# A change to a kernel

A Trainium2 kernel in raw Bass. Each change is traced through the code before it is run; then its result is given, and at the end why.

## The inputs

From the reference program:

~~~python
D_MODEL = 2048
BATCH = 1
SEQ = 256
DEPTH = 2
N_EVEN = (DEPTH + 1) // 2
N_ODD = DEPTH // 2
HEAD_DIM = 128
FOX_HEADS = (D_MODEL // 2) // HEAD_DIM
RET_HEADS = (D_MODEL // 2) // HEAD_DIM
FOX_WIDTH = FOX_HEADS * HEAD_DIM
RET_WIDTH = RET_HEADS * HEAD_DIM
Q_BLOCK = 128
RET_CHUNK = 128
S5_WIDTH = D_MODEL // 2
S5_GROUP = 16
S5_GROUPS = S5_WIDTH // S5_GROUP
S5_STATE = 64
CONV_WIDTH = D_MODEL // 2
CONV_K = 3
MEM_LEN = 256
XA_HEADS = 4
XA_HEAD_DIM = 128
XA_WIDTH = XA_HEADS * XA_HEAD_DIM
D_FF = 4 * D_MODEL
EVEN_IN = 3 * FOX_WIDTH + FOX_HEADS + 4 * RET_WIDTH
ODD_IN = S5_WIDTH + 3 * CONV_WIDTH
MIX_OUT = FOX_WIDTH + RET_WIDTH
EPS = 1e-6
ROPE_BASE = 10000.0
kernel_name = 'hybrid_fox_retnet_s5_shortconv_trunk'
F32 = jnp.float32
~~~

The reference program's inputs, by name, type and shape:

~~~text
x: float32 [1, 256, 2048]
mem: float32 [1, 256, 2048]
norm_mix: float32 [2, 2048]
norm_xattn: float32 [2, 2048]
norm_mlp: float32 [2, 2048]
norm_mem: float32 [2048]
norm_final: float32 [2048]
ab_w_in: float32 [1, 2048, 7176]
ab_b_forget: float32 [1, 8]
ab_w_out: float32 [1, 2048, 2048]
cd_w_in: float32 [1, 2048, 4096]
s5_a_re: float32 [1, 64, 64]
s5_a_im: float32 [1, 64, 64]
s5_b_re: float32 [1, 64, 64, 16]
s5_b_im: float32 [1, 64, 64, 16]
s5_c_re: float32 [1, 64, 16, 64]
s5_c_im: float32 [1, 64, 16, 64]
s5_d: float32 [1, 64, 16]
s5_log_step: float32 [1, 64, 64]
s5_w_glu: float32 [1, 1024, 1024]
conv_w: float32 [1, 3, 1024]
cd_w_out: float32 [1, 2048, 2048]
xa_wq: float32 [2, 2048, 512]
xa_wkv: float32 [2, 2048, 1024]
xa_wo: float32 [2, 512, 2048]
mlp_w1: float32 [2, 2048, 8192]
mlp_w2: float32 [2, 8192, 2048]
~~~

## The kernel

This version passes the check below. Parts that the changes do not touch are left out, as marked.

~~~python
from contextlib import ExitStack
import concourse.bass as bass
import numpy as np
from concourse import mybir
F32 = mybir.dt.float32
F32R = mybir.dt.float32r
BF16 = mybir.dt.bfloat16
I32 = mybir.dt.int32
ACT = mybir.ActivationFunctionType
ALU = mybir.AluOpType
AX = mybir.AxisListType
P = 128
D = 2048
L = 256
TOK = L // P
NB = 512
# ... lines 17 to 24 left out
G, GC, ST = 64, 16, 64
Q = G // 2
T8 = 8
J = L // T8
GW = T8 * GC
# ... lines 30 to 50 left out
def plan(kind, order=(0, 1, 2, 3), kbase=0):
# ... lines 52 to 64 left out
def trunk(nc, x, mem, norm_mix, norm_xattn, norm_mlp, norm_mem, norm_final, ab_w_in, ab_b_forget,
# ... lines 66 to 69 left out
    with ctx:
        def sb(name, shape, dt=F32):
            return ctx.enter_context(nc.sbuf_tensor(name, shape, dt))
        def sem(name):
            return ctx.enter_context(nc.semaphore(name))
        h = sb("h", [P, TOK, D])
        xt = [sb(f"xt_{n}", [P, 16, L], F32R) for n in ("hi", "lo")]
        yt = [sb(f"yt_{n}", [P, 16, L], F32R) for n in ("hi", "lo")]
# ... lines 78 to 92 left out
        kvk = sb("kvk", [P, 4, L])
        kvv = sb("kvv", [P, TOK, NB])
        A_SIZE = 11200
        arena = sb("arena", [P, A_SIZE])
        def view(at, n, pattern=None, p=P, **sizes):
            assert at + n <= A_SIZE
            a = arena[0:p, at:at + n]
            return a.rearrange(pattern, **sizes) if pattern else a
# ... lines 101 to 104 left out
        s5b = view(4480, 1024, "p (r q c) -> p r q c", r=2, q=Q)
        s5c = view(5504, 1024, "p (r q c) -> p r q c", r=2, q=Q)
# ... lines 107 to 117 left out
        ksb = view(3200, 240, p=2 * 2 * GC)
        ets = view(3680, 512)
        cz = [view(at_, 576, "p (q r w) -> p q r w", q=2, r=2) for at_ in (7616, 10240)]
# ... lines 121 to 128 left out
        ro = view(7168, 1024, "p (t n) -> p t n", t=TOK)
        pr = view(8192, 1024, "p (b n) -> p b n", b=2)
        pT = view(9216, 1024, "p (b n) -> p b n", b=2)
        dec = view(10240, 768, "p (h n) -> p h n", h=2)
        stat = sb("stat", [P, 8, 6])
        mv = sb("mv", [P, 8, 2])
        kst_nat = view(10176, 1024, "p (t n) -> p t n", t=TOK)
        kst = view(10176, 1024)
        trit = sb("trit", [P, L])
        lgt = sb("lgt", [P, 4, TOK, 8])
# ... lines 139 to 158 stand in the diff
        a8 = sb("a8", [P, 2, T8, Q])
        onat = view(9408, 1024, "p (t n) -> p t n", t=TOK)
        dsk = view(5120, 1024)
        yy = view(0, 2048, "p (t n) -> p t n", t=TOK)
        uu = view(2048, 2048, "p (t n) -> p t n", t=TOK)
        sg = view(4096, 2048, "p (t n) -> p t n", t=TOK)
        gfin = view(6144, 2048)
        fin = view(2048, 4096, "p (t n) -> p t n", t=TOK)
        acc = ctx.enter_context(nc.psum_tensor("acc", [P, 4, NB], F32))
        tp = ctx.enter_context(nc.psum_tensor("tp", [P, 2, NB], F32))
        at = ctx.enter_context(nc.psum_tensor("at", [P, 2, NB], F32))
        et_d = nc.dram_tensor("et_d", [P, Q, 2, GW], F32, kind="Internal").ap()
        ca_d = nc.dram_tensor("ca_d", [P, Q, 2, 144], F32, kind="Internal").ap()
        k_d = nc.dram_tensor("k_d", [GC, G, 240], F32, kind="Internal").ap()
        u_d = nc.dram_tensor("u_d", [L, G * GC], F32, kind="Internal").ap()
# ... lines 174 to 180 stand in the diff
        half_used = sem("half_used")
        acc_free = [sem(f"acc_free{p}") for p in range(2)]
        tp_full = sem("tp_full")
        tp_free = [sem(f"tp_free{b}") for b in range(2)]
        at_full = sem("at_full")
        at_free = [sem(f"at_free{b}") for b in range(2)]
        hi_put = sem("hi_put")
        hid_ready = sem("hid_ready")
        ssq_ready = sem("ssq_ready")
        var_ready, sd_ready, rstd_ready = sem("var_ready"), sem("sd_ready"), sem("rstd_ready")
# ... lines 191 to 202 left out
        ff_hi, ff_split, ff_z, ff_log, ff_act = (sem(n) for n in ("ff_hi", "ff_split", "ff_z", "ff_log", "ff_act"))
        c_ready = sem("c_ready")
        t_out = sem("t_out")
        s5_par, s5_sin, s5_lam, s5_inv, s5_pw = (sem(n) for n in (
            "s5_par", "s5_sin", "s5_lam", "s5_inv", "s5_pw"))
        s5_re, s5_im = sem("s5_re"), sem("s5_im")
        s5_used = sem("s5_used")
        et_out, k_out = sem("et_out"), sem("k_out")
        ca_out = [sem(f"ca_out{b}") for b in range(2)]
        prep_done, tab_zero = sem("prep_done"), sem("tab_zero")
# ... lines 213 to 222 stand in the diff
        y_ready, ge_ready, sig_ready, ssm_ready = (sem(n) for n in ("y_ready", "ge_ready", "sig_ready", "ssm_ready"))
        hg_ready, fin_act = sem("hg_ready"), sem("fin_act")
        fin_ready, out_done = sem("fin_ready"), sem("out_done")
        par_of = {n: i for i, n in enumerate((
            "lre", "lim", "ls", "step", "k", "r", "e", "mag", "th", "ph", "sin", "cos",
            "t1", "t2", "t3", "t4"))}
        E_UNITS = [("rq", 0), ("rk", 0), ("rv", 0), ("rg", 0), ("rq", 1), ("rk", 1), ("rv", 1),
                   ("rg", 1), ("fq", 0), ("fk", 0), ("fv", 0), ("fq", 1), ("fk", 1), ("fv", 1)]
        FW = 1024
        E_COL = {"fq": 0, "fk": FW, "fv": 2 * FW, "rq": 3 * FW + 8, "rk": 4 * FW + 8,
                 "rv": 5 * FW + 8, "rg": 6 * FW + 8}
# ... lines 234 to 241 stand in the diff
        SCALE = float(HD) ** -0.5
        at_before_ret = 3
        at_before_rows = at_before_ret + 8 + 8 + 4
        at_before_tab = at_before_rows + 3
        at_before_x = at_before_tab + 2 * 16
        at_before_y = at_before_x + 8
        tp_before_u = 2 + 2 * (4 + 4 + 2 + 8 + 2) + 8 + 16 + 2 * 12 + 8 + 4 * CHUNKS
        OB = 4 + 14 + 4 + 2 + 4 + 6 * CHUNKS
        block = ctx.enter_context(nc.Block())
        def wait_freed(eng, p, back):
# ... lines 252 to 259 left out
        def table_parts(coef, power, q0, n):
            shape = [P, 2, n, GC]
            cr, ci = (coef[:, r, q0:q0 + 2, :].unsqueeze(2).to_broadcast(shape) for r in range(2))
            pr_, pi_ = (power[:, r, 0:n, q0:q0 + 2].rearrange("p i q -> p q i").unsqueeze(3).to_broadcast(shape)
# ... lines 264 to 275 left out
        def _(sp):
            p = Place()
            p.n = {"half": 0, "unit": 0}
            def slab(i, src, first=False):
                if not first:
                    sp.wait_ge(lo_ready, p.at("half", 2 * i + 2 - 8))
                sp.dma_start(raw[:, i], src.rearrange("(k p) n -> p k n", p=P)).then_inc(raw_landed[i], 16)
            def load(kind, w, cols, order=(0, 1, 2, 3), row0=0, first=False, hook=None):
                for i in range(RING):
                    if kind == "heads":
                        if not first:
                            sp.wait_ge(lo_ready, p.at("half", 2 * i + 2 - 8))
                        sp.dma_start(raw[:, i].rearrange("p a (b n) -> p (a b) n", b=2),
# ... lines 289 to 291 left out
                    if kind == "mixed" and i < 2:
                        if not first:
                            sp.wait_ge(lo_ready, p.at("half", 2 * i + 2 - 8))
                        for b in range(2):
                            sp.dma_start(raw[:, i, 2 * b:2 * b + 2], w[i * 256:(i + 1) * 256, b * NB:(b + 1) * NB]
# ... lines 297 to 313 left out
            def mlp(layer, apart=()):
# ... lines 315 to 322 left out
                with sp.Fori(0, trips) as r:
# ... lines 324 to 328 left out
            sp.dma_start(ident[:, :], eye).then_inc(cst["id"], 16)
            for r0, src in ((MIX, norm_mix), (XAT, norm_xattn), (MLP, norm_mlp)):
                sp.dma_start(grow[r0:r0 + 32, :], src.rearrange("l (k p) -> (l k) p", p=P)).then_inc(cst["grow"], 16)
            sp.dma_start(grow[MEM:MEM + 16, :], norm_mem.rearrange("(k p) -> k p", p=P)).then_inc(cst["grow"], 16)
            sp.dma_start(crow[0:24, :], conv_w[0].rearrange("s (k p) -> (s k) p", p=P)).then_inc(cst["grow"], 16)
            def load_mem(b):
                sp.dma_start(memt[:, :, b * NB:(b + 1) * NB], mem[0].rearrange("(t p) n -> p t n", p=P)[
# ... lines 336 to 338 left out
            for dst, src in ((mask[:, :], causal), (cs[:, :, :, :], rope.rearrange("p (a t n) -> p a t n", a=2, t=TOK)),
                             (bfor[:, :], ab_b_forget[0:1, :].to_broadcast([P, 8]))):
                sp.dma_start(dst, src).then_inc(cst["cst"], 16)
            for b in range(BLOCKS):
                sp.dma_start(h[:, :, b * NB:(b + 1) * NB], x[0].rearrange("(t p) n -> p t n", p=P)[
# ... lines 344 to 353 left out
            mlp(0, TAB_CHUNKS)
            def s5_loads(s):
                for k in (s - X8_T - 6, s - X8_T - 5):
                    if 0 <= k < 8:
                        b = k % 3
                        if k == 0:
                            sp.wait_ge(u_out, 96)
                            sp.wait_ge(et_out, 16 * 16)
                        if k >= 3:
                            sp.wait_ge(tp_full, tp_before_u + k - 2)
                        for g in range(2):
                            sp.dma_start(Ucb[b][:, g], uc_d.rearrange("(s q) (j i) c -> s j q (i c)", s=2, i=T8)[
                                g, :, 4 * k:4 * k + 4, :]).then_inc(uc_in[b], 16)
# ... lines 367 to 386 stand in the diff
            for o in range(2):
                load("pair", cd_w_out[0], [2 * o * NB, (2 * o + 1) * NB], row0=1024,
                     hook=lambda i, o=o: s5_loads(8 * (8 + o) + 2 * i))
            load("seq", s5_w_glu[0], [0, NB])
            load("pair", cd_w_out[0], [0, NB])
            sp.wait_ge(at_full, at_before_y + 16)
            sp.wait_ge(kv_out, 32)
            sp.dma_start(kvk[:, :, :], kv_d[0].rearrange("p (h n) -> p h n", h=4)).then_inc(kv_in, 16)
            sp.dma_start(kvv[:, :, :], kv_d[1].rearrange("p (t n) -> p t n", t=TOK)).then_inc(kv_in, 16)
# ... lines 396 to 399 left out
            for b in (0, 2, 1, 3):
                sp.wait_ge(*((fin_act, b + 1) if b < 2 else (fin_ready, b - 1)))
                sp.dma_start(out[0].rearrange("(t p) n -> p t n", p=P)[:, :, b * NB:(b + 1) * NB],
                             fin[:, :, b * NB:(b + 1) * NB]).then_inc(out_done, 16)
            sp.wait_ge(out_done, 16 * BLOCKS)
        @block.tensor
        def _(pe):
# ... lines 407 to 464 left out
            def close_at(last):
                last.then_inc(at_full, 1)
                p.bump("at")
            def mm(o, lhsT, rhs, start=True, stop=True):
                return pe.matmul(o, lhsT, rhs, start=start, stop=stop)
# ... lines 470 to 488 left out
            def s5_chunk(k):
# ... lines 490 to 499 left out
                for r in range(2):
                    for q in range(2):
                        last = mm(bank[2 * GC * q:2 * GC * (q + 1), 0:GW], eb[:, b, q, r, :],
                                  cz[b][:, q, r, 0:GW], r == 0, r == 1)
# ... lines 504 to 508 left out
            def s5_tables(t):
                if t == 0:
                    assert p.n["at"] == at_before_tab
                if t in CHUNK_T:
                    s5_chunk(CHUNK_T.index(t))
            for u in range(4):
# ... lines 515 to 523 left out
                unit("full", yt, y_tok, after)
            def forget_logits():
                pe.wait_ge(ff_split, 1)
                bank = open_at()
                for kt in range(16):
                    xh, xl = (v[:, kt, :] for v in xt)
                    mm(bank[:, 0:L], wffs[0][:, kt, :], xh, kt == 0, False)
                    mm(bank[:, 0:L], wffs[0][:, kt, :], xl, False, False)
                    last = mm(bank[:, 0:L], wffs[1][:, kt, :], xh, False, kt == 15)
# ... lines 533 to 540 left out
            def forget_sums():
# ... lines 542 to 544 left out
                mm(bank[0:8, 0:L], lgt[:, 0, 0, :], trit[:, :], True, False)
                close_at(mm(bank[0:8, P:L], lgt[:, 0, 1, :], trit[:, 0:P], False, True))
            decayed = {}
            def ret_scores(hh):
                bank = open_at()
                decayed[hh] = (p.n["at"] % 2, p.n["at"] // 2 + 1)
                mm(bank[:, 0:L], kT[:, hh, 0:P], qT[:, hh, :])
                close_at(mm(bank[:, L:L + P], kT[:, hh, P:L], qT[:, hh, P:L]))
            def ret_out(g, hh):
# ... lines 554 to 556 left out
                mm(bank[:, 0:P], pT[:, b, 0:P], vn[:, 0, hh * P:(hh + 1) * P])
                mm(bank[:, P:L], pT[:, b, P:L], vn[:, 0, hh * P:(hh + 1) * P], True, False)
                close_tp(mm(bank[:, P:L], pT[:, b, L:L + P], vn[:, 1, hh * P:(hh + 1) * P], False, True))
            def fox_scores(g, hh):
# ... lines 561 to 564 left out
                for t in range(TOK):
                    o = bank[:, t * P:t * P + (t + 1) * P]
                    n = (t + 1) * P
                    mm(o, qT[:, hh, t * P:(t + 1) * P], kT[:, hh, 0:n], True, False)
                    mm(o, c8[:, 0, t * P:(t + 1) * P], ident[0:8, hd:hd + 1].to_broadcast([8, n]), False, False)
                    mm(o, ident[0:8, hd:hd + 1].to_broadcast([8, P]), c8[:, 1, 0:n], False, False)
                    last = mm(bank[:, (2 * t) * P:(2 * t + 1) * P], ident[:, :], mask[:, :], False, True)
# ... lines 572 to 581 left out
            def fox_out(hh, token, kt):
# ... lines 583 to 585 left out
                mm(bank[:, 0:L], vn[:, 0, hh * P:(hh + 1) * P], pT[:, b, 0:L], True, False)
                y_tok[kt] = close_tp(mm(bank[:, P:L], vn[:, 1, hh * P:(hh + 1) * P], pT[:, b, L:L + P],
# ... lines 588 to 657 left out
            for n in range(BLOCKS):
                unit("full", yt, y_tok, lambda i, n=n: out_proj(n, i), order=OUT_ORDER)
# ... lines 660 to 681 left out
            def attention_and_out(layer, first_after):
                turned = {}
                b0 = p.n["block"]
                def scores(hh):
# ... lines 686 to 690 left out
                    mm(bank[:, 0:L], qT[:, hh, 0:P], kvk[:, hh, :])
                    close_at(mm(bank[:, L:2 * L], qT[:, hh, P:L], kvk[:, hh, :]))
# ... lines 693 to 701 left out
                def head_out(hh):
# ... lines 703 to 705 left out
                    mm(bank[:, 0:L], kvv[:, 0, hh * P:(hh + 1) * P], pT[:, b, 0:L], True, False)
                    y_tok[hh] = close_tp(mm(bank[:, 0:L], kvv[:, 1, hh * P:(hh + 1) * P],
# ... lines 708 to 739 left out
                unit("mixed", yt, y_tok, after)
# ... lines 741 to 745 left out
            def mlp(final, params=None, tables=None):
                apart = TAB_CHUNKS if tables else ()
# ... lines 748 to 752 left out
                def step(first, last, beside=None, t0=0):
# ... lines 754 to 766 left out
                    unit("pair", yt, y_tok, u_after(2))
# ... lines 768 to 772 left out
                    unit("pair", yt, y_tok, last_after if last and not final else u_after(3))
# ... lines 774 to 784 left out
            def s5_u(k):
                Uc = Ucb[k % 3]
                assert p.n["tp"] == tp_before_u + k, p.n["tp"]
                pe.wait_ge(uc_in[k % 3], 32 * (k // 3 + 1))
                bank = open_tp()
                for q in range(4):
                    for r in range(2):
                        last = pe.transpose(bank[:, (2 * q + r) * J:(2 * q + r + 1) * J],
                                            Uc[:, r, q, :], ident[0:J, 0:J])
# ... lines 794 to 799 stand in the diff
                for q in range(4):
                    for r in range(2):
# ... lines 802 to 823 stand in the diff
                    s5_x(t - X8_T - 2)
                if 0 <= t - X8_T < 8:
                    s5_u(t - X8_T)
                if 0 <= t - Y_T < 16:
                    s5_y(t - Y_T)
            def conv_steps(o, i):
                prev = O_UNITS[o - 1] if 0 < o <= 8 else None
                if prev and prev[0] == "gc" and i == 2:
                    wait_freed(pe, p, 1)
# ... lines 833 to 843 left out
            def conv_out(i):
                odd_after(9, i)
                if i in (4, 5):
                    b = i - 4
                    pe.wait_ge(ge_ready, b + 1)
                    transpose_block(yy[:, :, b * NB:(b + 1) * NB], x_tok, 4 * b)
# ... lines 850 to 852 left out
            unit("pair", yt, y_tok, lambda i: odd_after(8, i), kbase=8)
            unit("pair", yt, y_tok, conv_out, kbase=8)
            unit("seq", xt, x_tok, lambda i: gated(0) if i == 6 else None)
            unit("pair", yt, y_tok, lambda i: gated(1) if i == 1 else None)
# ... lines 857 to 861 left out
            unit("pair", yt, y_tok, last_out)
# ... lines 863 to 865 left out
        def _(act):
# ... lines 867 to 870 left out
            def link(ins):
                steps[0] += 1
                ins.then_inc(act_step, 1)
                act.wait_ge(act_step, steps[0])
# ... lines 875 to 933 left out
            def at_copy(copies):
                n = p.n["at"]
                act.wait_ge(at_full, n + 1)
# ... lines 937 to 946 left out
            hi_parts(yt, 0, MEM)
# ... lines 948 to 956 left out
            def s5_tables(t):
                if t - 4 not in CHUNK_T:
                    return
                k = CHUNK_T.index(t - 4)
# ... lines 961 to 970 left out
                at_copy(lambda bank: [(ksb[:, 112:240], bank[0:2 * 2 * GC, 0:GW])])
                n = p.n["at"]
                act.wait_ge(at_free[(n - 1) % 2], (n - 1) // 2 + 1)
                for q in range(2):
                    act.dma_start(k_d.rearrange("c (s k q) w -> k q s c w", s=2, q=2)[k, q],
                                  ksb[2 * GC * q:2 * GC * (q + 1), :]).then_inc(k_out, 16)
            for u in range(4):
                def slot(i, u=u):
                    if u == 0 and i in (1, 3, 5):
                        hi_parts(yt, 4 + 4 * (i // 2), MEM)
# ... lines 981 to 984 left out
                    if u and i == 3:
                        scaled(kvv if u == 2 else kst_nat, 0)
                    if u in (1, 3) and i == 5:
                        if u == 1:
                            copy_tp([(flat(kvk[:, 2 * b:2 * b + 2, :]), 2 * L) for b in range(2)])
# ... lines 990 to 1016 left out
            def hi_head(kt):
                act.wait_ge(tp_full, p.at("tp", 1))
                act.activation(yt[0][:, kt, :], tp[:, p.n["tp"] % 2, 0:L], ACT.Copy).then_inc(hi_put, 1)
# ... lines 1020 to 1035 left out
            def even_slots(e, i):
# ... lines 1037 to 1051 left out
                if e == 1 and i == 5:
                    act.wait_ge(ff_z, 1)
                    link(act.activation(lgt[:, 2], lgt[:, 1], ACT.Exp, scale=-1.0))
# ... lines 1055 to 1087 left out
                if two_back and two_back[0] == "rg" and i == 4:
                    hi_parts(yt, 8 + 4 * two_back[1])
# ... lines 1090 to 1165 left out
            def mlp(layer, row, next_row, final, params=None, tables=None):
                apart = TAB_CHUNKS if tables else ()
                trips = CHUNKS - 2 - len(apart)
                def step(first, last, beside=None, t0=0):
                    def slot_of(u):
                        def slot(i):
                            if beside:
                                beside(t0 + 8 * u + i)
                            if u in (1, 2):
                                if i == 3:
                                    scaled(nat, row, ACT.Relu)
                                if i == 5:
                                    hi_parts(yt, 4 * (u - 1))
# ... lines 1179 to 1209 left out
            attention_and_out(0, xq_first, MLP)
            mlp(0, 3, MIX + 16, False, s5_params, s5_tables)
            def s5_slots(t):
                k = t - 3 - X8_T
                if 0 <= k < 8:
                    act.wait_ge(tp_full, p.at("tp", 1))
                    b = p.n["tp"] % 2
                    act.activation(UT[:, :, 4 * k:4 * k + 4, :], tp[:, b, 0:2 * 4 * J].rearrange(
                        "p (q r j) -> p r q j", q=4, r=2), ACT.Copy).then_inc(tp_free[b], 1)
                    p.bump("tp")
# ... lines 1220 to 1240 stand in the diff
                    if i == 6:
                        root(4)
                prev = O_UNITS[o - 1] if 1 <= o <= 8 else None
                if prev and i == (2 if prev[0] == "gb" else 3):
                    if prev[0] == "u":
                        if prev[1]:
                            act.wait_ge(u_out, 48)
                        scaled(onat, 4)
                    elif prev[0] == "h":
                        scaled(hn, 4)
# ... lines 1251 to 1256 left out
                if prev and prev[0] == "gb" and i == 5:
                    for b in range(2):
                        act.wait_ge(gb_prod, 2 * prev[1] + b + 1)
                        act.activation(yt[0][:, 8 + 4 * prev[1] + 2 * b:8 + 4 * prev[1] + 2 * b + 2, :],
# ... lines 1261 to 1270 left out
            def conv_out_slots(i):
                odd_slots(9, i)
                if i == 4:
                    for b in range(2):
                        act.wait_ge(y_ready, b + 1)
                        act.activation(yy[:, :, b * NB:(b + 1) * NB], yy[:, :, b * NB:(b + 1) * NB],
# ... lines 1277 to 1287 left out
            def gate_slots(i):
                if i == 1:
                    hi_parts(yt, 0)
                if i == 2:
                    open_gate(1, parity(p, 1), 0)
                if i == 4:
                    hi_parts(yt, 4)
# ... lines 1295 to 1326 left out
        def _(dve):
# ... lines 1328 to 1330 left out
            def link(ins):
                steps[0] += 1
                ins.then_inc(dve_step, 1)
                dve.wait_ge(dve_step, steps[0])
# ... lines 1335 to 1369 left out
            def mean_square(m):
                dve.wait_ge(ssq_ready, 4 * (m + 1))
                link(dve.tensor_reduce(nrm[:, 2, 0:2], ssq[:, :, :], AX.X, ALU.add))
                dve.tensor_scalar(nrm[:, 0, 0:2], nrm[:, 2, 0:2], 1.0 / D, EPS, ALU.mult, ALU.add)\
                   .then_inc(var_ready, 1)
            def inverse_root(dst, w, count):
                dve.wait_ge(sd_ready, count)
                link(dve.reciprocal(nrm[:, 2, 0:w], nrm[:, 1, 0:w]))
                link(dve.tensor_tensor(nrm[:, 3, 0:w], nrm[:, 2, 0:w], nrm[:, 2, 0:w], ALU.mult))
                link(dve.tensor_tensor(nrm[:, 3, 0:w], nrm[:, 3, 0:w], nrm[:, 0, 0:w], ALU.mult))
                link(dve.tensor_scalar(nrm[:, 3, 0:w], nrm[:, 3, 0:w], -0.5, 1.5, ALU.mult, ALU.add))
# ... lines 1381 to 1386 left out
            lo_parts(yt, 0, MEM)
            def s5_params(t):
                if t == 0:
                    p.bump("at", 3)
                if t == SIN_T - 1:
                    dve.wait_ge(s5_lam, 1)
                    dve.reciprocal(par[:, par_of["t2"], :], par[:, par_of["t1"], :]).then_inc(s5_inv, 1)
            def re_tables(t):
                if t not in DVE_T:
                    return
                k = DVE_T.index(t)
# ... lines 1398 to 1401 left out
                if k >= 2:
                    dve.wait_ge(at_full, at_before_tab + 2 * (k - 1))
                    dve.wait_ge(ca_out[b], 16 * (k // 2))
                e = etab[:, b, :, 0, :].rearrange("p q (i c) -> p q i c", i=T8)
                br, bi, pbr, pbi = table_parts(s5b, pb, q0, T8)
                tv = vtmp3[:, 0:2 * GW].rearrange("p (q i c) -> p q i c", q=2, i=T8)
                cr, ci, pr_, pi_ = table_parts(s5c, pw, q0, 9)
                t1 = vtmp2.rearrange("p (q i c) -> p q i c", q=2, i=9)
                t2 = vtmp.rearrange("p (q i c) -> p q i c", q=2, i=9)
                dve.tensor_tensor(e, br, pbr, ALU.mult)
                dve.tensor_tensor(tv, bi, pbi, ALU.mult)
                dve.tensor_tensor(t1, cr, pr_, ALU.mult)
                link(dve.tensor_tensor(t2, ci, pi_, ALU.mult))
                dve.tensor_tensor(e, e, tv, ALU.subtract)
                link(dve.tensor_tensor(cz[b][:, :, 0, :].rearrange("p q (i c) -> p q i c", i=9), t1, t2, ALU.add))
                for s in range(2):
                    ln = slice(64 * s, 64 * s + 64)
                    last = dve.tensor_copy(eb[ln, b, :, 0, s * GC:(s + 1) * GC], e[ln, :, T8 - 1, :])
                last.then_inc(s5_re, 1)
            for u in range(4):
                def slot(i, u=u):
                    if u == 0 and i in (1, 3, 5):
                        lo_parts(yt, 4 + 4 * (i // 2), MEM)
# ... lines 1425 to 1433 left out
            def softmax_max(causal, scale=None, row=None, ahead=0):
                n, m = p.n["at"] + ahead, p.bump("sm") - 1
                dve.wait_ge(at_full, n + 1)
# ... lines 1437 to 1439 left out
                link(last)
# ... lines 1441 to 1446 left out
            def softmax_norm(causal, ahead=0):
                n, m = p.n["at"], p.n["sm"] - 1 - ahead
                dve.wait_ge(at_free[n % 2], n // 2 + 1)
                link(dve.reciprocal(smx[:, m % 2, 2, :], smx[:, m % 2, 1, :]))
# ... lines 1451 to 1456 left out
            def lo_head(kt, turned=1):
# ... lines 1458 to 1460 left out
                dve.tensor_tensor(yt[1][:, kt, :], tp[:, b, 0:L], yt[0][:, kt, :].bitcast(F32), ALU.subtract)\
# ... lines 1462 to 1473 left out
            def decay(g, hh):
                n = p.n["at"]
                dve.wait_ge(at_full, n + 1)
# ... lines 1477 to 1480 left out
            def ro_stats(hh):
# ... lines 1482 to 1486 left out
                if hh == 3:
                    link(last)
                    for k in range(8):
                        last = dve.bn_aggr(mv[:, k, :], stat[:, k, :])
                    link(last)
                    dve.tensor_scalar(nrm[:, 0, :], mv[:, :, 1], EPS, None, ALU.add).then_inc(var_ready, 1)
            def even_slots(e, i):
# ... lines 1494 to 1504 left out
                if e == 1 and i == 4:
                    p.bump("at")
                    n = p.n["at"]
                    dve.wait_ge(at_full, n + 1)
# ... lines 1509 to 1540 left out
                if two_back and two_back[0] == "rg" and i == 4:
                    lo_parts(yt, 8 + 4 * two_back[1])
# ... lines 1543 to 1568 left out
            def attention_and_out(layer, first, m, mlp_row):
                def query_slots(i):
                    first(i)
                    if i == 7:
# ... lines 1573 to 1575 left out
                        link(last)
# ... lines 1577 to 1598 left out
            def mlp(layer, m, next_row, final, params=None, tables=None):
                apart = TAB_CHUNKS if tables else ()
                trips = CHUNKS - 2 - len(apart)
                def step(first, last, beside=None, t0=0):
                    def slot_of(u):
                        def slot(i):
                            if u in (1, 2):
# ... lines 1606 to 1609 left out
                                if i == 5:
                                    lo_parts(yt, 4 * (u - 1))
# ... lines 1612 to 1656 left out
            def convolve(g):
                n = p.n["tp"]
                for b in range(2):
                    dve.wait_ge(tp_free[(n + b) % 2], (n + b) // 2 + 1)
                for s in range(3):
                    for k in range(4):
                        w = gain[:, 112 + (2 - s) * 8 + 4 * g + k:112 + (2 - s) * 8 + 4 * g + k + 1]
                        if s == 0:
                            last = dve.tensor_scalar(cv[:, k, :], zT[:, k, :], w, None, ALU.mult)
                        else:
                            last = dve.scalar_tensor_tensor(
                                out=cv[:, k, s:], in0=zT[:, k, 0:L - s], scalar=w, in1=cv[:, k, s:],
# ... lines 1669 to 1699 stand in the diff
                    link(last)
            def odd_slots(o, i):
                t = 8 * o + i
                if o == 0:
                    pair_slots(i, MIX + 16)
                    if i == 6:
                        mean_square(4)
                    if i == 7:
                        rms(4, root_count(4))
                prev = O_UNITS[o - 1] if 1 <= o <= 8 else None
# ... lines 1710 to 1715 left out
                            out=hn[:, tt, :], in0=acc[:, 2 * par_ + tt, :], scalar=rstd[:, 4, tt:tt + 1],
                            in1=hn[:, tt, :], op0=ALU.mult, op1=ALU.mult)
                    last.then_inc(acc_free[par_], 1)
                if prev and prev[0] == "gc" and i == 6:
                    convolve(prev[1])
                if prev and prev[0] == "gb" and i == 4:
                    n = p.n["tp"]
                    for b in range(2):
                        dve.wait_ge(tp_full, n + b + 1)
                        dve.tensor_tensor(cv[:, 2 * b:2 * b + 2, :], tp[:, (n + b) % 2, :].rearrange(
# ... lines 1726 to 1734 stand in the diff
                    scan(t - SCAN_T)
            for o in range(8):
                unit("full", lambda i, o=o: odd_slots(o, i))
            def conv_adds(i, n):
                if i in (1, 3):
                    add_block(n + i // 2, 2 - i // 2, -2 if i == 1 else 0)
            unit("pair", lambda i: odd_slots(8, i))
            def conv_out_slots(i):
# ... lines 1743 to 1749 stand in the diff
                        for t in range(TOK):
                            last = dve.tensor_tensor(uu[:, t, c], uu[:, t, c], dsk[:, c], ALU.mult)
                        link(last)
                        dve.tensor_tensor(yy[:, :, c], yy[:, :, c], uu[:, :, c], ALU.add).then_inc(y_ready, 1)
                if i == 7:
                    for b in range(2):
                        lo_parts(xt, 4 * b)
            unit("pair", conv_out_slots)
            def open_gate(b, block):
                c = slice(b * NB, (b + 1) * NB)
                dve.wait_ge(acc_free[block % 2], block // 2 + 1)
                dve.tensor_tensor(sg[:, :, c], sg[:, :, c], yy[:, :, c], ALU.mult).then_inc(ssm_ready, 1)
# ... lines 1762 to 1766 left out
            def gate_slots(i):
                if i == 1:
                    lo_parts(yt, 0)
                if i == 2:
                    open_gate(1, p.n["block"] - 1)
                if i == 4:
                    lo_parts(yt, 4)
# ... lines 1774 to 1807 left out
        def _(pool):
            steps = [0]
            def link(ins):
                steps[0] += 1
                ins.then_inc(pool_step, 1)
                pool.wait_ge(pool_step, steps[0])
            def tt(o, a, b, op):
                link(pool.tensor_tensor(o, a, b, op))
            def ts(o, a, s1, s2, op0, op1=None):
                if s2 is None:
                    link(pool.tensor_scalar(o, a, s1, None, op0))
                else:
                    link(pool.tensor_scalar(o, a, s1, s2, op0, op1))
# ... lines 1821 to 1833 left out
            def rotary(b):
# ... lines 1835 to 1837 left out
                t1, t2 = n4[:, :, :, 0:64], n4[:, :, :, 64:128]
                c, s = (cs[:, a].unsqueeze(2).to_broadcast([P, TOK, 4, 64]) for a in range(2))
                tt(rtmp[:, 0], t2, s, ALU.mult)
                tt(rtmp[:, 1], t1, s, ALU.mult)
                tt(r4[:, :, :, 0:64], t1, c, ALU.mult)
                tt(r4[:, :, :, 64:128], t2, c, ALU.mult)
# ... lines 1844 to 1848 left out
            def norm_and_gate(g):
# ... lines 1850 to 1852 left out
                tt(r3, r3, mv[:, :, 0:1].to_broadcast([P, 8, P]), ALU.subtract)
                tt(r3, r3, mv[:, :, 1:2].to_broadcast([P, 8, P]), ALU.mult)
# ... lines 1855 to 1886 left out
            def exp_into(o, v, tmp):
# ... lines 1888 to 1901 left out
                link(pool.tensor_copy(t.bitcast(I32), k))
# ... lines 1903 to 1925 left out
            pool.tensor_tensor(T["t1"], X[7], X[8], ALU.add).then_inc(s5_lam, 1)
# ... lines 1927 to 1938 left out
            tt(X[1], X[1], T["t2"], ALU.mult)
# ... lines 1940 to 1942 left out
            tt(X[2], X[2], T["t2"], ALU.mult)
            link(pool.tensor_copy(pb[:, 0, 7, :], X[1]))
            link(pool.tensor_copy(pb[:, 1, 7, :], X[2]))
            def times(o, v, re, im):
                tt(X[4], v[:, 0], re, ALU.mult)
                tt(X[5], v[:, 1], im, ALU.mult)
                tt(X[6], v[:, 0], im, ALU.mult)
                tt(X[7], v[:, 1], re, ALU.mult)
# ... lines 1951 to 1954 left out
            link(pool.memset(pw[:, 0, 0, :], 1.0))
            link(pool.memset(pw[:, 1, 0, :], 0.0))
            for k in range(1, 9):
                times(pw[:, :, k, :], pw[:, :, k - 1, :], a_re, a_im)
            for r in range(2):
                link(pool.tensor_copy(a8[:, r, 0, :], pw[:, r, 8, :]))
            for k in range(1, T8):
                times(a8[:, :, k, :], a8[:, :, k - 1, :], a8[:, 0, 0, :], a8[:, 1, 0, :])
            pool.tensor_scalar(pw[:, 1, :, :], pw[:, 1, :, :], -1.0, None, ALU.mult).then_inc(prep_done, 1)
            pool.wait_ge(prep_done, 1)
            for k in range(16):
                b, q0 = k % 2, 2 * k
                if k == 0:
                    link(pool.memset(ksb[:, 0:112], 0.0))
                    pool.memset(gtmp[:, 0:1], 0.0).then_inc(ksb_zero, 1)
                    pool.wait_ge(ksb_zero, 1)
                if k >= 2:
                    pool.wait_ge(at_full, at_before_tab + 2 * (k - 1))
                    pool.wait_ge(ca_out[b], 16 * (k // 2))
                e = etab[:, b, :, 1, :].rearrange("p q (i c) -> p q i c", i=T8)
                br, bi, pbr, pbi = table_parts(s5b, pb, q0, T8)
                tv = gtmp[:, 0:2 * GW].rearrange("p (q i c) -> p q i c", q=2, i=T8)
# ... lines 1977 to 1980 left out
                t1 = gtmp2.rearrange("p (q i c) -> p q i c", q=2, i=9)
                t2 = gtmp.rearrange("p (q i c) -> p q i c", q=2, i=9)
                tt(t1, cr, pi_, ALU.mult)
                tt(t2, ci, pr_, ALU.mult)
                for s in range(2):
                    ln = slice(64 * s, 64 * s + 64)
                    link(pool.tensor_copy(eb[ln, b, :, 1, s * GC:(s + 1) * GC], e[ln, :, T8 - 1, :]))
                last = pool.tensor_tensor(cz[b][:, :, 1, :].rearrange("p q (i c) -> p q i c", i=9), t1, t2,
                                          ALU.subtract)
                last.then_inc(s5_im, 1)
                pool.wait_ge(s5_im, k + 1)
            pool.wait_ge(k_out, 32 * 16)
            for i in range(T8):
# ... lines 1994 to 2011 stand in the diff
                .then_inc(cst["gf"], 16)
            pool.wait_ge(cst["gf"], 16)
            for b in range(2):
                wait_block(OB + 8 + 4 + 2 + 4 + 2 + 4 + 6 * CHUNKS - 4 + b)
                c = slice(b * NB, (b + 1) * NB)
                pool.tensor_tensor(fin[:, :, c], h[:, :, c], gfin[:, c].unsqueeze(1).to_broadcast([P, TOK, NB]),
                                   ALU.mult).then_inc(hg_ready, 1)
                pool.wait_ge(hg_ready, b + 1)
_INS = ["x", "mem", "norm_mix", "norm_xattn", "norm_mlp", "norm_mem", "norm_final", "ab_w_in", "ab_b_forget",
# ... lines 2021 to 2036 left out
def kernel(**inputs):
# ... lines 2038 to 2043 left out
    for name, a in given.items():
        arrays[f"in_{name}"] = a
        args.append(nc.dram_tensor(f"in_{name}", a.shape, mybir.dt.from_np(a.dtype), kind="ExternalInput").ap())
    args.append(nc.dram_tensor("out_0", (1, L, D), F32, kind="ExternalOutput").ap())
# ... lines 2048 to 2050 left out
~~~

## The check

Each version is built for the chip and then run in the instruction-level simulator with its race detector on. The run must end, and the outputs must be finite and agree with the reference within bounds. A version can fail by a data race, a semaphore race, a deadlock, NaN or inf, wrong values, a read of memory that it has not written, or a refusal by the build. The simulator fills memory that was never written with NaN and refuses most reads of bytes that still belong to an earlier tile.

## Change 1, to the kernel above

~~~diff
--- before.py
+++ after.py
@@ -139,20 +139,24 @@
         wff = view(0, 2048, "p (k n) -> p k n", k=16)
         wffs = [v[:, 0:8, :].rearrange("p k (a n) -> p (k a) n", n=P) for v in yt]
         zT8 = sb("zT8", [8, L])
-        UT = view(0, 2048, "p (r q j) -> p r q j", r=2, q=Q)
-        S = view(2048, 2048, "p (r q j) -> p r q j", r=2, q=Q)
-        Ucb = [view(4096, 1024, "p (r q w) -> p r q w", p=J, r=2, q=4),
+        CB = J // T8
+        UT0 = view(0, 2112, "p (r q j) -> p r q j", r=2, q=Q)
+        UT = UT0[:, :, :, 1:J + 1]
+        S = view(2112, 2048, "p (r j q) -> p r j q", r=2, q=Q)
+        Ucb = [view(4160, 1024, "p (r q w) -> p r q w", p=J, r=2, q=4),
                kvk[0:J].rearrange("p h n -> p (h n)").rearrange("p (r q w) -> p r q w", r=2, q=4)]
         Ucb.append(view(7360, 1024, "p (r q w) -> p r q w", p=J, r=2, q=4))
-        Yc = view(4096, 1024, "p (b i r n) -> p b i r n", p=J, b=2, i=T8, r=2)
-        ETb = [view(5120, 1024, "p (q r w) -> p q r w", q=4, r=2),
+        Yc = view(4160, 512, "p (b i n) -> p b i n", p=2 * J, b=2, i=T8)
+        ETb = [view(5184, 1024, "p (q r w) -> p q r w", q=4, r=2),
                kvv[:, :, :].rearrange("p t n -> p (t n)").rearrange("p (q r w) -> p q r w", q=4, r=2)]
         ETb.append(view(8384, 1024, "p (q r w) -> p q r w", q=4, r=2))
-        Tc = view(5120, 1024, "p (b s q w) -> p b s q w", b=2, s=2, q=2)
-        CAb = [t.rearrange("p (q r s w) -> p q r s w", q=2, r=2, s=2) for t in (
-            kvk[:, :, :].rearrange("p h n -> p (h n)"), kvv[:, :, :].rearrange("p t n -> p (t n)"))]
-        rc = [view(at_, 512, "p (r q i) -> p r q i", r=2, q=Q) for at_ in (4096, 4608)]
-        a8n = view(10432, 256, "p (k q) -> p k q", k=T8)
+        Tc = [t.rearrange("p (s q w) -> p s q w", s=2, q=2) for t in (
+            view(5184, 512), view(5696, 512), kvk[:, 0:2].rearrange("p h n -> p (h n)"),
+            kvk[:, 2:4].rearrange("p h n -> p (h n)"))]
+        CAb = [yt[n][:, 4 * b:4 * b + 4, :].rearrange("p k n -> p (k n)").bitcast(F32)
+               .rearrange("p (q r s w) -> p q r s w", q=2, r=2, s=2) for n in range(2) for b in range(2)]
+        rc = [view(at_, 512) for at_ in (4160, 4672)]
+        a8x = view(10432, 512, "p (r k q) -> p r k q", r=2, k=T8)
         hn = view(6336, 1024, "p (t n) -> p t n", t=TOK)
         zT = view(7360, 1024, "p (k n) -> p k n", k=4)
         cv = view(8384, 1024, "p (k n) -> p k n", k=4)
@@ -174,7 +178,7 @@
         uc_d = nc.dram_tensor("uc_d", [G, L, GC], F32, kind="Internal").ap()
         kv_d = nc.dram_tensor("kv_d", [2, P, 1024], F32, kind="Internal").ap()
         t_d = nc.dram_tensor("t_d", [P, G, GW], F32, kind="Internal").ap()
-        y_d = nc.dram_tensor("y_d", [L, G * GC], F32, kind="Internal").ap()
+        y_d = nc.dram_tensor("y_d", [2, L, Q * GC], F32, kind="Internal").ap()
         raw_landed = [sem(f"raw_landed{s}") for s in range(RING)]
         hi_ready = sem("hi_ready")
         lo_ready = sem("lo_ready")
@@ -213,10 +217,10 @@
         ksb_zero = sem("ksb_zero")
         u_out = sem("u_out")
         uc_in, et_in = ([sem(f"{n}{b}") for b in range(3)] for n in ("uc_in", "et_in"))
-        ca_in = [sem(f"ca_in{b}") for b in range(2)]
-        t_in = [sem(f"t_in{b}") for b in range(2)]
+        ca_in = [sem(f"ca_in{b}") for b in range(4)]
+        t_in = [sem(f"t_in{b}") for b in range(4)]
         ut_ready, x8_ready, scan_ready = sem("ut_ready"), sem("x8_ready"), sem("scan_ready")
-        scan_zero = sem("scan_zero")
+        ut_zero = sem("ut_zero")
         ca_zero = sem("ca_zero")
         y_out, y_in = [sem(f"y_out{b}") for b in range(2)], sem("y_in")
         z_ready, cv_ready, gb_prod = sem("z_ready"), sem("cv_ready"), sem("gb_prod")
@@ -234,8 +238,8 @@
         O_UNITS = [("u", 0), ("u", 1), ("h", 0), ("gc", 0), ("gb", 0), ("h", 1), ("gc", 1), ("gb", 1)]
         O_COL = {"u": 0, "h": 1024, "gb": 2048, "gc": 3072}
         OUT_ORDER = (2, 3, 0, 1)
-        TAB_CHUNKS = (5, 6)
-        DVE_T = [3 * k for k in range(16)]
+        TAB_CHUNKS = (4, 5, 6)
+        DVE_T = [6 * k for k in range(16)]
         CHUNK_T = [t + 2 for t in DVE_T]
         ROWS_T, SIN_T = 8, 29
         X8_T, SCAN_T, Y_T = 25, 39, 50
@@ -367,20 +371,20 @@
                         if k >= 3:
                             sp.wait_ge(at_full, at_before_x + k - 2)
                         sp.dma_start(ETb[b], et_d[:, 4 * k:4 * k + 4]).then_inc(et_in[b], 16)
-                for k in (s - Y_T - 6, s - Y_T - 5):
+                for k in (s - Y_T - 4, s - Y_T - 3):
                     if 0 <= k < 16:
-                        b = k % 2
+                        b = k % 4
                         if k == 0:
                             sp.wait_ge(t_out, 16 * T8)
                             for c in range(2):
                                 sp.wait_ge(ca_out[c], 16 * 8)
                             sp.wait_ge(ca_zero, 2)
-                        sp.wait_ge(at_full, at_before_y + max(k - 1, 0))
+                        sp.wait_ge(at_full, at_before_y + max(k - 3, 0))
                         for g in range(2):
                             ln = slice(64 * g, 64 * g + 64)
                             sp.dma_start(CAb[b][ln, :, :, g, :], ca_d[ln, 2 * k:2 * k + 2, :, GC:])\
                                 .then_inc(ca_in[b], 16)
-                        sp.dma_start(Tc[:, b], t_d.rearrange("p (s q) w -> p s q w", s=2)[
+                        sp.dma_start(Tc[b], t_d.rearrange("p (s q) w -> p s q w", s=2)[
                             :, :, 2 * k:2 * k + 2, :]).then_inc(t_in[b], 16)
             for o, (name, g) in enumerate(O_UNITS):
                 load("full", cd_w_in[0], [O_COL[name] + g * NB], hook=lambda i, o=o: s5_loads(8 * o + 2 * i))
@@ -794,6 +798,8 @@
                 u_tok[k] = close_tp(last)
             def s5_x(k):
                 wait_tp_read(pe, u_tok.pop(k))
+                if k == 0:
+                    pe.wait_ge(ut_zero, 1)
                 ETc = ETb[k % 3]
                 pe.wait_ge(et_in[k % 3], 16 * (k // 3 + 1))
                 bank = open_at()
@@ -802,22 +808,22 @@
                         for s in range(2):
                             ln = slice(64 * s, 64 * s + 64)
                             last = mm(bank[ln, (2 * q + r) * J:(2 * q + r + 1) * J], ETc[:, q, r, ln],
-                                      UT[:, s, 4 * k + q, :])
+                                      UT0[:, s, 4 * k + q, 0:J])
                 close_at(last)
             def s5_y(k):
-                b = k % 2
+                b = k % 4
                 if k == 0:
                     pe.wait_ge(scan_ready, 1)
-                pe.wait_ge(ca_in[b], 32 * (k // 2 + 1))
-                pe.wait_ge(t_in[b], 16 * (k // 2 + 1))
+                pe.wait_ge(ca_in[b], 32 * (k // 4 + 1))
+                pe.wait_ge(t_in[b], 16 * (k // 4 + 1))
                 bank = open_at()
                 assert p.n["at"] == at_before_y + k
                 parts = [(q, s, bank[J * (2 * q + s):J * (2 * q + s + 1), 0:GW]) for q in range(2) for s in range(2)]
                 for r in range(2):
                     for q, s, o in parts:
-                        mm(o, S[:, r, 2 * k + q, :], CAb[b][:, q, r, s, :], r == 0, False)
+                        mm(o, S[:, r, :, 2 * k + q], CAb[b][:, q, r, s, :], r == 0, False)
                 for q, s, o in parts:
-                    last = mm(o, UT[:, s, 2 * k + q, :], Tc[:, b, s, q, :], False, True)
+                    last = mm(o, UT[:, s, 2 * k + q, :], Tc[b][:, s, q, :], False, True)
                 close_at(last)
             def s5_steps(t):
                 if 0 <= t - X8_T - 2 < 8:
@@ -1220,21 +1226,21 @@
                 k = t - 5 - X8_T
                 if 0 <= k < 8:
                     at_copy(lambda bank: [
-                        (S[:, r, 4 * k:4 * k + 4, 1:J], bank[:, 0:8 * J].rearrange(
-                            "p (q r j) -> p r q j", q=4, r=2)[:, r, :, 0:J - 1]) for r in range(2)])
+                        (S[:, r, :, 4 * k:4 * k + 4].rearrange("p j q -> p q j"),
+                         bank[:, 0:8 * J].rearrange("p (q r j) -> p r q j", q=4, r=2)[:, r])
+                        for r in range(2)])
                 k = t - 3 - Y_T
                 if 0 <= k < 16:
                     b = k % 2
                     if k >= 2:
-                        act.wait_ge(y_out[b], 32 * (k // 2))
+                        act.wait_ge(y_out[b], 16 * (k // 2))
                     at_copy(lambda bank: [
-                        (Yc[:, b, :, s, q * GC:(q + 1) * GC], bank[J * (2 * q + s):J * (2 * q + s + 1), 0:GW]
-                         .rearrange("p (i c) -> p i c", i=T8)) for q in range(2) for s in range(2)])
+                        (Yc[:, b, :, q * GC:(q + 1) * GC], bank[2 * J * q:2 * J * (q + 1), 0:GW]
+                         .rearrange("p (i c) -> p i c", i=T8)) for q in range(2)])
                     n = p.n["at"] - 1
                     act.wait_ge(at_free[n % 2], n // 2 + 1)
-                    for s in range(2):
-                        act.dma_start(y_d.rearrange("(j i) (s n) -> s j i n", i=T8, s=2)[
-                            s, :, :, 2 * GC * k:2 * GC * (k + 1)], Yc[:, b, :, s, :]).then_inc(y_out[b], 16)
+                    act.dma_start(y_d.rearrange("s (j i) n -> (s j) i n", i=T8)[
+                        :, :, 2 * GC * k:2 * GC * (k + 1)], Yc[:, b]).then_inc(y_out[b], 16)
             def odd_slots(o, i):
                 if o == 0:
                     pair_slots(i, MIX + 16)
@@ -1669,31 +1675,32 @@
                                 op0=ALU.mult, op1=ALU.add)
                     link(last)
                 p.bump("tp", 2)
-            S5 = S.rearrange("p r q (c i) -> p r q c i", i=T8)
-            CB = J // T8
-            def advance(now, before, powers, less, n):
-                t1, t2 = (v[:, :, :, 0:n] for v in rc)
+            S5 = S.rearrange("p r (c i) q -> p r c i q", i=T8)
+            def advance(now, before, re, im, shape):
+                t1, t2 = (v[:, 0:2 * shape[0] * Q].rearrange("p (r n q) -> p r n q", r=2, q=Q) for v in rc)
+                dve.tensor_tensor(t1, before, re, ALU.mult)
                 for r in range(2):
-                    dve.tensor_tensor(t1[:, r], before(r), powers(0), ALU.mult)
-                dve.tensor_tensor(t2[:, 0], before(1), less, ALU.mult)
-                link(dve.tensor_tensor(t2[:, 1], before(0), powers(1), ALU.mult))
+                    last = dve.tensor_tensor(t2[:, r], before[:, 1 - r], im[:, r], ALU.mult)
+                link(last)
                 link(dve.tensor_tensor(t1, t1, t2, ALU.add))
                 return dve.tensor_tensor(now, now, t1, ALU.add)
             def scan(m):
                 if m == 0:
-                    link(dve.tensor_scalar(a8n, a8[:, 1], -1.0, None, ALU.mult))
-                    dve.wait_ge(scan_zero, 1)
+                    dve.tensor_scalar(a8x[:, 0], a8[:, 1], -1.0, None, ALU.mult)
+                    link(dve.tensor_copy(a8x[:, 1], a8[:, 1]))
                     for n in (at_before_x + 6, at_before_x + 7):
                         dve.wait_ge(at_free[n % 2], n // 2 + 1)
                 if m < T8 - 1:
                     i = m + 1
-                    last = advance(S5[:, :, :, :, i], lambda r: S5[:, r, :, :, i - 1],
-                                   lambda r: a8[:, r, 0, :].unsqueeze(2).to_broadcast([P, Q, CB]),
-                                   a8n[:, 0, :].unsqueeze(2).to_broadcast([P, Q, CB]), CB)
+                    wide = [P, 2, CB, Q]
+                    last = advance(S5[:, :, :, i, :], S5[:, :, :, i - 1, :],
+                                   a8[:, 0, 0, :].unsqueeze(1).unsqueeze(1).to_broadcast(wide),
+                                   a8x[:, :, 0, :].unsqueeze(2).to_broadcast(wide), (CB,))
                 else:
                     c = m - T8 + 2
-                    last = advance(S5[:, :, :, c, :], lambda r: S5[:, r, :, c - 1, T8 - 1:T8].to_broadcast([P, Q, T8]),
-                                   lambda r: a8[:, r].rearrange("p k q -> p q k"), a8n.rearrange("p k q -> p q k"), T8)
+                    wide = [P, 2, T8, Q]
+                    last = advance(S5[:, :, c], S5[:, :, c - 1, T8 - 1, :].unsqueeze(2).to_broadcast(wide),
+                                   a8[:, 0].unsqueeze(1).to_broadcast(wide), a8x, (T8,))
                 if m == T8 + CB - 3:
                     last.then_inc(scan_ready, 1)
                 else:
@@ -1726,9 +1733,6 @@
                             "p (k n) -> p k n", k=2), cv[:, 2 * b:2 * b + 2, :], ALU.mult).then_inc(gb_prod, 1)
                 if prev and prev[0] == "gb" and i == 5:
                     lo_parts(yt, 8 + 4 * prev[1], src=cv)
-                if t - X8_T - 13 in (0, 1):
-                    dve.wait_ge(at_full, at_before_y)
-                    dve.memset((kvk, kvv)[t - X8_T - 13][:, :, :], 0.0).then_inc(ca_zero, 1)
                 if 0 <= t - 3 - X8_T < 8:
                     p.bump("tp")
                 if 0 <= t - SCAN_T < T8 + CB - 2:
@@ -1743,7 +1747,7 @@
                 odd_slots(9, i)
                 conv_adds(i, 0)
                 if i == 4:
-                    dve.wait_ge(y_in, 32)
+                    dve.wait_ge(y_in, 48)
                     dve.wait_ge(cst["dsk"], 16)
                     for b in range(2):
                         c = slice(b * NB, (b + 1) * NB)
@@ -1994,18 +1998,23 @@
                 pool.dma_start(t_d[i * GC:(i + 1) * GC], k_d[:, :, 112 - GC * i:240 - GC * i]).then_inc(t_out, 16)
             for g in range(2):
                 wait_block(OB + g)
+                if g == 0:
+                    pool.memset(UT0[:, :, :, 0:1], 0.0).then_inc(ut_zero, 1)
                 pool.dma_start(u_d.rearrange("(t p) n -> p t n", p=P)[:, :, g * NB:(g + 1) * NB], onat)\
                     .then_inc(u_out, 16)
                 for t in range(TOK):
                     pool.dma_start(uc_d.rearrange("g (t p) c -> t p g c", t=TOK)[
                         t, :, g * Q:(g + 1) * Q, :], onat[:, t, :].rearrange("p (g c) -> p g c", c=GC))\
                         .then_inc(u_out, 16)
-            pool.memset(S[:, :, :, 0:1], 0.0).then_inc(scan_zero, 1)
+            for n in range(2):
+                pool.memset(yt[n][:, 0:8, :].bitcast(F32), 0.0).then_inc(ca_zero, 1)
             for b in range(2):
-                pool.wait_ge(y_out[b], 32 * 8)
+                pool.wait_ge(y_out[b], 16 * 8)
             pool.dma_start(dsk, s5_d[0].rearrange("(a g) c -> a (g c)", a=1).to_broadcast([P, G * GC]))\
                 .then_inc(cst["dsk"], 16)
-            pool.dma_start(yy, y_d.rearrange("(t p) n -> p t n", p=P)).then_inc(y_in, 16)
+            for s in range(2):
+                pool.dma_start(yy[:, :, s * NB:(s + 1) * NB], y_d[s].rearrange("(t p) n -> p t n", p=P))\
+                    .then_inc(y_in, 16)
             pool.dma_start(uu, u_d.rearrange("(t p) n -> p t n", p=P)).then_inc(y_in, 16)
             wait_block(OB + 8 + 4 + 2 + 4 + 2 + 4)
             pool.dma_start(gfin, norm_final.rearrange("(a n) -> a n", a=1).to_broadcast([P, D]))\
~~~

### Trace

1. Hunks in diff order.
- Views: `UT0` (33 columns per row) with `UT` inside it, `S` as (r, j, q), `Ucb`, `Yc`, `ETb`, `Tc` (four), `CAb` (four, in `yt`), `rc`, `a8x`.
- `y_d` becomes [2, L, 512].
- Semaphores: `ca_in` and `t_in` grow to four, `scan_zero` goes, `ut_zero` comes.
- Schedule: `TAB_CHUNKS = (4, 5, 6)`, `DVE_T = [6 * k ...]`.
- SP: Y loads use `k % 4`, two steps earlier.
- PE: `s5_x` waits `ut_zero` and reads `UT0[..., 0:J]`; `s5_y` uses four buffers.
- ACT: new `S` layout, merged `Yc` copies, one `y_d` store per k.
- DVE: scan rewritten, `ca_zero` memsets removed, `y_in` 48.
- Pool: memsets of `UT0` column 0 and `yt` tiles 0:8, `y_out` 128, `yy` loaded in two.

2. Sizes. `UT0` is 2*32*33 = 2112, at 0..2112. `S` is 2112..4160. `Ucb[0]` is 4160..5184, `ETb[0]` 5184..6208, `hn` starts at 6336. `Yc` is 2*8*32 = 512, at 4160..4672. `a8x` is 2*8*32 = 512, at 10432..10944, below 11200 and after `onat`, which ends at 10432. Every view fits.

3. Shifted input. Does `S` keep a zero first column? x reads `UT0[:, s, 4k+q, 0:J]`: element 0 is the Pool zero, element j is U(j-1). Output column 0 is therefore 0 and column j is the x of j-1, which is what the old copy into `1:J` produced. ACT writes all 32 columns. `pe.wait_ge(ut_zero, 1)` stands before the first read, and the ACT writes go to columns 1..32 only. Closed by that wait.

4. Is the early memset over 0..2112 safe against table data? Pool has passed `pool.wait_ge(k_out, 32 * 16)`, which follows PE's last table chunk, and the `s5_re`/`s5_im` producers behind it. `cz` lies at 7616 and 10240, outside. The views of lines 101 to 117 are partly left out. Nothing printed conflicts.

5. Scan algebra. `t1 = before * re`; `t2[r] = before[1-r] * im[r]` with `a8x[:,0] = -im` and `a8x[:,1] = +im`. The real part is S0*re - S1*im and the imaginary part S1*re + S0*im: right. m = 0 gives i = 1, m = 6 gives i = 7, m = 7 gives c = 1, m = 9 gives c = 3 and increments `scan_ready`. The carry reads `S5[:, :, c-1, 7, :]` broadcast over 8, matched with powers k = 0..7. Scratch is 2*4*32 = 256, then 2*8*32 = 512, within `rc`. Each operand has three free dims, as `S5[:, :, :, i, :]` needs. `link(last)` separates products from the sum. `rc` overlies `Ucb[0]`, but the two `at_free` waits on x 6 and x 7 follow all u reads. Closed.

6. Y buffers. k uses k%4: k = 4 waits `at_full` >= at_before_y + 1, which is y 0; k = 15 waits +12, which is y 11. Each wait covers the previous user. PE waits 32*(k//4+1) and 16*(k//4+1): k = 0 gives 32/16, k = 15 gives 128/64. Two CA DMAs and one T DMA per k agree. The k = 0 wait on at_before_y ends all x reads of `ETb[0]` and u reads of `kvk`.

7. Can SP stall against PE? At s = 54, k = 0 and 1. At s it waits at latest on y k-4 with k = s-53, hence PE step about s-7. Weight slabs up to about s-2 are already issued. PE y 0 at t = 50 needs SP at s = 54, whose slab wait reaches half 48 only. No cycle there.

8. `CAb` in `yt` tiles 0..7. The odd conv outputs write tiles 8..15 (`8 + 4 * prev[1]`), and the out units read `kbase=8`. The memset follows `wait_block(OB + 1)`, after the MLP's reads. `sp.wait_ge(ca_zero, 2)` precedes the DMAs, and the unwritten half stays zero. `hi_parts(yt, 0)` comes in `gate_slots`, after all y copies on ACT. F32 bitcasts match F32 `S`. Closed.

9. Output. The bank rows for q are 64q + 32s + j, so `bank[2J*q:2J*(q+1)]` gives (s j) on 64 partitions, matching `(s j) i n`. Columns 32k..32k+31 fill 512. Eight stores per parity give 128, the Pool wait. `yy` in two plus `uu` give 48. Closed.

10. Table schedule. `DVE_T` is 0, 6, ..., 90, and `CHUNK_T` is 2, 8, ..., 92. ACT serves chunk k only where `if t - 4 not in CHUNK_T: return` lets it through: t = 6 for k = 0, t = 48 for k = 7, t = 96 for k = 15. How many values does t take? `beside(t0 + 8 * u + i)` gives 8 slots per unit. PE prints `u_after(2)` and `u_after(3)`, so u is 0..3 and one MLP chunk spans 32 values. Six blocks per chunk (`6*CHUNKS`) also fit two single and two pair units. Three chunks in `TAB_CHUNKS` give 0..95.

11. The old schedule needed 45, 47 and 51 within 0..63, ample room. The new one lets DVE (90) and PE (92) in, but ACT's last service falls at 96, one past the end. `step(first, last, beside=None, t0=0)` runs without the hook by default. The lines that call `step` are left out, so a hook on the following chunk cannot be excluded.

12. If t stops at 95, what follows? ACT never executes the chunk-15 copy into `ksb[:, 112:240]` nor its two `k_d` stores. `k_out` stops at 15*32 = 480, while Pool waits `pool.wait_ge(k_out, 32 * 16)` = 512 for ever. Then `u_out` never rises, and if it gets that far SP stays at `sp.wait_ge(u_out, 96)`, weights stop, PE starves. ACT's `at` counter also lags by chunk 15. No other printed line adds to `k_out`.

13. Ranking. Buffers, shifts, counts and layouts close. What remains is the one-past-the-end ACT slot at t = 96, which would hang on every schedule if the hook runs only on the three named chunks. The printed counts (32 per chunk, three chunks) favour that. Should the left-out caller extend the hook, the version passes, with the `yt`-resident `CAb` as its riskiest access, closed by `sp.wait_ge(ca_zero, 2)`. The forecast is a hang, with Pool at `k_out`.

Verdict before the run: it deadlocks (chance of passing: 40 in 100).

### Result

The version deadlocked.

~~~text
DeadlockException: Deadlock detected!
simulate(): machine quiescent with 17 timeline(s) still parked — deadlock:
  core 0 I-13124: parked on SemWait { wait: SyncWait { sync_type: semaphore, id: 170, ant_name: Some("et_out"), wait_mode: sem_ge_imm, wait_value: Some(256), wait_reg: None }, receive_overhead_ns: 4 }
  core 0 I-15831: parked on SemWait { wait: SyncWait { sync_type: semaphore, id: 104, ant_name: Some("hi_ready"), wait_mode: sem_ge_imm, wait_value: Some(449), wait_reg: None }, receive_overhead_ns: 7 }
  core 0 I-17652: parked on SemWait { wait: SyncWait { sync_type: semaphore, id: 171, ant_name: Some("k_out"), wait_mode: sem_ge_imm, wait_value: Some(512), wait_reg: None }, receive_overhead_ns: 8 }
[cut]
~~~

## Trying a fix

Steps 10 to 12 found this: without t = 96, `k_out` ends at 480 under the parked 512. `et_out` below 256 likely lacks the same chunk's store; `hi_ready` 449 likely follows. The cut message names no engines. ACT's last table step must fall within 0 to 95.

~~~diff
--- before.py
+++ after.py
@@ -240,5 +240,5 @@
         OUT_ORDER = (2, 3, 0, 1)
         TAB_CHUNKS = (4, 5, 6)
-        DVE_T = [6 * k for k in range(16)]
+        DVE_T = [5 * k for k in range(16)]
         CHUNK_T = [t + 2 for t in DVE_T]
         ROWS_T, SIN_T = 8, 29
~~~

With spacing 5 the last DVE, PE and ACT steps are 75, 77 and 81, inside 0 to 95, so ACT serves all sixteen chunks and `k_out` reaches 512. ACT serves chunk k at 5k + 6, still before PE's next chunk at 5k + 7. Counts and space are unchanged. The risk is a second fault in the odd layer, which the hang kept from running: the new scan, the shared `yt` buffers or the early `UT0` memset. Chance of passing: 77 in 100.

The patched version passed the check.

The pass bears out the cause: ending ACT's table service at 81 lets all sixteen chunks run, and the later odd-layer phases passed too (not run on a chip). This cures the fault. It gives up the spacing of six, keeping the three chunks and leaving the last slots without table work. ACT's two `t - 4` lines were another place to mend, untried. What the try said of `et_out` and `hi_ready` rested on left-out lines.

## Why change 1 failed

The deciding rule is that a semaphore wait needs every increment it counts; it comes from the code and the message. Before the change, the last DVE, PE and ACT table steps were 45, 47 and 51, all inside the two chunks' slots 0 to 63. A chip would hang too, since the missing DMAs are never issued there.

The trace in hindsight. The forecast was right. Steps 10 to 12 decided it, and their account of the missing last ACT slot holds. Step 5's "Each operand has three free dims" is too broad, since the two `t2` products take operands with two.

Step 12's "SP stays at `sp.wait_ge(u_out, 96)`" is not shown by the cut message. The step also missed the `et_out` wait. The printed SP line for it stands behind `u_out`, which needs Pool past `k_out`, so I-13124 is likely another wait, in left-out lines.

Steps 11 and 13 left open whether the hook runs past the three chunks. The deadlock speaks against it, and the patched version, which needs no slot past 81, passed. Step 10's 32 slots per chunk partly rested on left-out lines. Step 4's partly unseen views and the closed buffer, scan and layout steps fit the patched version's pass.

To carry over. When a pipelined schedule is stretched over more slots, add each engine's offset to the last item and compare the latest slot with the number of slots the host loop really offers.
